# A change to a kernel

A Trainium2 kernel in raw Bass. Each change is traced through the code before it is run; then its result is given, and at the end why.

## The inputs

From the reference program:

~~~python
D_MODEL = 2048
BATCH = 1
SEQ = 256
DEPTH = 2
DEC_BATCH = 8
DEC_SEQ = 4
PAST_LEN = 2048
PAGE_SIZE = 128
ATTN_WIDTH = D_MODEL // 2
HG_WIDTH = D_MODEL // 4
CONV_WIDTH = D_MODEL // 4
MIX_WIDTH = ATTN_WIDTH + HG_WIDTH + CONV_WIDTH
HEAD_DIM = 64
N_Q_HEADS = ATTN_WIDTH // HEAD_DIM
N_KV_HEADS = N_Q_HEADS // 4
Q_PER_KV = N_Q_HEADS // N_KV_HEADS
KV_WIDTH = N_KV_HEADS * HEAD_DIM
WINDOW = 128
ROPE_THETA = 500000.0
ROT_DIM = HEAD_DIM // 4
ATTN_SCALE = HEAD_DIM ** -0.5
NEG_BIG = -1e30
HG_DV = 128
HG_HEADS = HG_WIDTH // HG_DV
HG_DK = 128
HG_KEY = HG_HEADS * HG_DK
HG_CHUNK = 64
LB_TINY = 1e-30
CONV_K = 3
D_FF = -(-8 * D_MODEL // (3 * 256)) * 256
NORM_EPS = 1e-6
IN_SIZES = (ATTN_WIDTH, KV_WIDTH, KV_WIDTH,
            HG_KEY, HG_KEY, HG_WIDTH, HG_WIDTH,
            CONV_WIDTH, CONV_WIDTH, CONV_WIDTH)
IN_WIDTH = sum(IN_SIZES)
kernel_name = "hymba_swa_hgrn2_shortconv_decode_step"
_drawn_inputs = setup_inputs
def setup_inputs(seed: int = 0) -> dict:
    key = jax.random.key(seed)
    ks = jax.random.split(key, 17)
    f32 = jnp.float32
    win_buf = min(WINDOW, PAST_LEN)
    nrm = lambda k, shape, s: jax.random.normal(k, shape, f32) * s
    return {
        "x_prompt": nrm(ks[0], (BATCH, SEQ, D_MODEL), 1.0),
        "x_sample": nrm(ks[1], (DEC_BATCH, DEC_SEQ, D_MODEL), 1.0),
        "cache_attn_k": nrm(ks[2], (DEPTH, DEC_BATCH, win_buf, N_KV_HEADS, HEAD_DIM), 1.0),
        "cache_attn_v": nrm(ks[3], (DEPTH, DEC_BATCH, win_buf, N_KV_HEADS, HEAD_DIM), 1.0),
        "state_hgrn": nrm(ks[4], (DEPTH, DEC_BATCH, HG_HEADS, HG_DK, HG_DV), 0.5),
        "state_conv": nrm(ks[5], (DEPTH, DEC_BATCH, CONV_K - 1, CONV_WIDTH), 1.0),
        "w_in": nrm(ks[6], (DEPTH, D_MODEL, IN_WIDTH), D_MODEL ** -0.5),
        "attn_sink": nrm(ks[7], (DEPTH, N_Q_HEADS), 1.0),
        "hgrn_lower_bounds": nrm(ks[8], (DEPTH, HG_KEY), 0.1),
        "hgrn_norm": 1.0 + nrm(ks[9], (DEPTH, HG_HEADS, HG_DV), 0.02),
        "conv_w": nrm(ks[10], (DEPTH, CONV_K, CONV_WIDTH), CONV_K ** -0.5),
        "w_out": nrm(ks[11], (DEPTH, MIX_WIDTH, D_MODEL), MIX_WIDTH ** -0.5),
        "norm_mix": 1.0 + nrm(ks[12], (DEPTH, D_MODEL), 0.02),
        "norm_ffn": 1.0 + nrm(ks[13], (DEPTH, D_MODEL), 0.02),
        "w_gate_up": nrm(ks[14], (DEPTH, D_MODEL, 2 * D_FF), D_MODEL ** -0.5),
        "w_down": nrm(ks[15], (DEPTH, D_FF, D_MODEL), D_FF ** -0.5),
        "norm_final": 1.0 + nrm(ks[16], (D_MODEL,), 0.02),
    }
def setup_inputs(seed=0):
    import zlib
    import numpy as np
    out = dict(_drawn_inputs(seed))
    spreads = {}
    factors = {'attn_sink': 2.998, 'hgrn_norm': 6.808, 'norm_ffn': 2.948, 'norm_final': 2.899}
    for name, (base, spread) in spreads.items():
        noise = np.random.default_rng([zlib.crc32(name.encode()), seed]).standard_normal(out[name].shape)
        drawn = base * np.exp(spread * noise) if base else spread * noise
        out[name] = __import__('jax').numpy.asarray(drawn.astype(out[name].dtype))
    for name, factor in factors.items():
        out[name] = (out[name] * factor).astype(out[name].dtype)
    return out
~~~

## The kernel

This version passes the check below. Parts that the changes do not touch are left out, as marked.

~~~python
from contextlib import ExitStack
import concourse.bass as bass
from concourse import mybir
ALU = mybir.AluOpType
ACT = mybir.ActivationFunctionType
AX = mybir.AxisListType
F32 = mybir.dt.float32
F32R = mybir.dt.float32r
P = 128
D_MODEL = 2048
SEQ = 256
DEPTH = 2
DEC_BATCH, DEC_SEQ = 8, 4
SAMP = DEC_BATCH * DEC_SEQ
TOK = SEQ + SAMP
# ... lines 16 to 18 left out
HG_HEADS, HG_D = 4, 128
# ... lines 20 to 25 left out
NEG_BIG = -1e30
ATTN_SCALE = HEAD_DIM ** -0.5
HG_SCALE = HG_D ** -0.5
KC = D_MODEL // P
IN_TILES = 40
SLAB_K, SLAB_N = 4, 256
FF_TILES = D_FF // P
FF_PART = (24, 20)
# ... lines 34 to 40 stand in the diff
UP_SLABS = [f // 2 * 2 * (KC // SLAB_K) for f in FF_PART]
UP_GROUPS = [f for f in FF_PART]
DOWN_SLABS = [KC // 2 * (f // SLAB_K) for f in FF_PART]
DOWN_GROUPS = KC // 2
# ... lines 45 to 47 left out
STORED = (0, 2, 6, 10, 14, KC)
SUB = 2
AWAKE = 23
COPIES = P // SAMP
NEW_STATE = ((0, 0), (1, 0), (2, 0), (3, P))
CACHE_PART = 2 * DEPTH * DEC_BATCH // (DEPTH * HG_HEADS)
HALVES = [1 << i for i in range(7)]
MASKED = (1, 2, 3, 4)
C_COS, C_SIN, C_ROT, C_ID, C_MASKP, C_HM, C_MC, C_MN, C_SM, C_VM, C_LB = range(11)
C_WIDTH = (TOK, TOK, P, P, 3 * P, P, P, SAMP, SAMP, DEC_BATCH, DEPTH * DEPTH)
C_AT = [sum(C_WIDTH[:i]) for i in range(len(C_WIDTH) + 1)]
P_GAIN, P_LB, P_HN, P_CW, P_SP, P_SS = range(6)
P_WIDTH = ((2 * DEPTH + 1) * KC, DEPTH * HG_HEADS, DEPTH * HG_HEADS, DEPTH * CONV_K * 4, DEPTH * N_Q, DEPTH * N_KV)
P_AT = [sum(P_WIDTH[:i]) for i in range(len(P_WIDTH) + 1)]
class Steps:
# ... lines 63 to 65 left out
    def step(self, name):
        assert self.names[self.n % len(self.names)] == name, (name, self.names[self.n % len(self.names)])
# ... lines 68 to 75 left out
def build(nc, wstream, x_in, consts, params, conv_buf, kt_cache, v_cache, caches, s_cache,
          y_out, kp_out, vp_out, ks_out, vs_out, caches_out, hp_out, hs_out, cv_out):
    ctx = ExitStack()
    with ctx:
        def sem(name):
            return ctx.enter_context(nc.semaphore(name))
        place = [nc.sbuf_base + (-nc.sbuf_base) % 32]
        def size(shape):
            n = 4
            for d in shape[1:]:
                n *= d
            return n + (-n) % 32
        def sb(name, shape, dt=F32):
            t = nc.alloc_sbuf_tensor_at(name, shape, dt, offset=place[0])
            place[0] += size(shape)
            assert place[0] <= nc.sbuf_usable_end, (name, place[0], nc.sbuf_usable_end)
            return t
        def area(nbytes):
            at = place[0]
            place[0] += nbytes
            assert place[0] <= nc.sbuf_usable_end, (place[0], nc.sbuf_usable_end)
            return [at, at + nbytes]
        def sub(where, name, shape, dt=F32):
            t = nc.alloc_sbuf_tensor_at(name, shape, dt, offset=where[0])
# ... lines 100 to 124 stand in the diff
        over = [wide[0], wide[0] + size([P, Q0, TOK])]
        ah = sub(over, "ah", [P, 8, TOK], F32R)
        al = sub(over, "al", [P, 8, TOK], F32R)
# ... lines 128 to 158 stand in the diff
        sig_q = sub(u, "sig_q", [P, TOK])
        sig_g = sub(u, "sig_g", [P, TOK])
        gate = sub(u, "gate", [P, TOK])
        f = sub(u, "f", [P, TOK])
        q = sub(u, "q", [P, TOK])
        osq = sub(u, "osq", [P, TOK])
        qk = sub(t, "qk", [P, 3, 2, TOK])
        tot = sub(t, "tot", [P, TOK])
        AT = sub(t, "AT", [P, 3, P])
# ... lines 168 to 178 stand in the diff
        over = [tail[0], temp[1]]
        up = sub(over, "up", [P, 4, UPW])
        yc = sub(over, "yc", [P, 4, UPW - 2])
# ... lines 182 to 199 stand in the diff
        cbuf = sub(t, "cbuf", [P, 4, 2 * DEC_BATCH])
        free = pj[:, 0:Q0, :].rearrange("p (a b) t -> p a b t", b=4)
        q_partner, k_partner = free[:, :, 0:2, :], free[:, 0:2, 2, :]
        gp = [ctx.enter_context(nc.psum_tensor(f"gp{i}", [P, 512], F32)) for i in range(4)]
        mb = [ctx.enter_context(nc.psum_tensor(f"mb{i}", [P, 512], F32)) for i in range(4)]
# ... lines 205 to 221 stand in the diff
            return qk[:, (1, 0, 2)[i % 3], 1, :]
        TOT_AT = [None, 0, 144, 216, 248, 264, 272, 276]
        def lev_t(i):
            return f[:, 0:TOK] if i == 0 else tot[:, TOT_AT[i]:TOT_AT[i] + (TOK if i < 3 else SEQ) // (1 << i)]
        xg = nc.alloc_sbuf_tensor_at("xg", [P, KC, TOK], F32, offset=xh_at)
        def pcol(i, k):
            return par[:, bass.ds(P_AT[i] + k, 1)]
# ... lines 229 to 231 left out
        ones_set = sem("ones_set")
# ... lines 233 to 235 left out
        hi_ready = sem("hi_ready")
# ... lines 237 to 258 left out
        hv = Steps(sem("hgrn_vector"), ["l2", "qz", "l3", "base", "e1", "l4", "e2", "l5", "e3", "l6", "l7", "l8",
                                        "e4", "bs", "e1s", "ssa", "ssb", "ri", "o1", "o2", "ml"])
        hs = Steps(sem("hgrn_sigmoids"), ["sig_f", "sig_nf", "sig_q", "sig_g"])
        ha = Steps(sem("hgrn_scalar"), ["vt", "far", "kt", "X", "hp", "osq", "osb", "root", "mh"])
        hp = Steps(sem("hgrn_gpsimd"), ["vst", "gate", "vm"])
# ... lines 264 to 267 left out
        h_store = sem("hgrn_state_stored")
        cvv = Steps(sem("conv_vector"), ["pad", "u", "us", "w0", "w1", "w2", "cm", "cms", "ml"])
# ... lines 270 to 273 left out
        av = Steps(sem("attn_vector"), ["sc0", "mx0", "mm0", "nm0", "ds0", "den0", "rec0", "p0"]
                   + ["sc1", "mx1", "mm1", "nm1", "ds1", "den1", "rec1", "p1", "al0"]
                   + ["sc2", "mx2", "mm2", "nm2", "ds2", "den2", "rec2", "p2", "al1"]
                   + ["sc3", "mx3", "mm3", "nm3", "ds3", "den3", "rec3", "p3", "al2", "al3"]
                   + ["ssn", "smx", "smm", "snm", "sds", "sden", "srec", "sp", "asb", "sal"])
# ... lines 279 to 284 left out
        rv = Steps(sem("rotary_vector"), ["sin", "cos", "rot", "sin1", "cos1", "rot1"])
# ... lines 286 to 297 left out
        mix_hi, mix_lo = (mh, ah), (ml, al)
        def hgrn_over(eng, l):
            for s in (ho, hv, ha, hs, hp, ht):
                eng.wait_ge(s.sem, s.before(l * HG_HEADS + HG_HEADS))
            apart(eng)
        def hgrn_stored(eng, l):
            eng.wait_ge(h_store, l * (32 * HG_HEADS) + (32 * HG_HEADS + 32))
# ... lines 305 to 309 left out
        def _(sp):
            def load(n, slot, src):
                sp.wait_ge(lo_ready, n + 1)
                sp.dma_start(raw[slot][:], wstream[bass.ds(src, 1)].rearrange("s p (c n) -> p (s c) n", c=SLAB_K)
                             ).then_inc(raw_ready[slot], 16)
# ... lines 315 to 325 left out
        def _(a):
            a.dma_start(par[:], params).then_inc(par_loaded, 16)
# ... lines 328 to 330 left out
                a.sem_inc(s.sem, s.start)
            a.sem_inc(h_store, 32)
            def hi(n4, s):
# ... lines 334 to 340 stand in the diff
                for c in range(2):
                    m = a.activation(xh[:, bass.ds(2 * j + c, 1), :], x[:, bass.ds(2 * j + c, 1), :], ACT.Copy,
                                     scale=pcol(P_GAIN, tn * KC + 2 * j + c))
                m.then_inc(xh_new, 1)
            def times_gain(c):
                a.activation(xg[:, bass.ds(c, 1), :], x[:, bass.ds(c, 1), :], ACT.Copy,
                             scale=pcol(P_GAIN, 2 * DEPTH * KC + c)).then_inc(xg_ready, 1)
            def last_pair():
                a.activation(one_col[:, 0:1], eps[:], ACT.Sqrt)
                for c in range(2):
                    a.wait_ge(x_last, c + 1)
                    a.activation(gs[:, c, :], x[:, KC - 2 + c, :], ACT.Square).then_inc(sq_last, 1)
                root(2 * DEPTH)
                for c in range(2):
                    times_gain(KC - 2 + c)
            def root(tn):
                a.wait_ge(ms_ready, tn + 1)
                a.activation(rootx[:], mb[3][:, 0:TOK], ACT.Sqrt, bias=eps[:]).then_inc(root_ready, 1)
            def sigmoids(T, h, used):
                for name, dst, src, sgn in (("sig_f", sig_f, HF, 1.0), ("sig_nf", sig_nf, HF, -1.0),
# ... lines 361 to 363 left out
                    a.activation(dst[:], pj[:, bass.ds(src + h, 1), :].rearrange("p o t -> p (o t)"), ACT.Sigmoid,
                                 scale=sgn).then_inc(hs.sem, hs.step(name))
                    yield
            def swapped_keys(l, gg):
                a.wait_ge(rv.sem, rv.at(l, "rot"))
                a.wait_ge(hp.sem, hp.before(l * HG_HEADS + HG_HEADS))
                a.wait_ge(at.sem, at.before(2 * l + gg))
                apart(a)
                a.activation(krx[0:64, :], pj[64:128, KV + gg, :], ACT.Copy)
                a.activation(krx[64:128, :], pj[0:64, KV + gg, :], ACT.Copy).then_inc(aa.sem, aa.step("krx"))
            def hgrn(T, h, l, last):
# ... lines 375 to 378 left out
                a.activation(vk[:, 0:2, :], mb[2][:, 0:256].rearrange("p (m e) -> p m e", m=2), ACT.Copy)
                a.activation(xs[P - SAMP:P, :], mb[2][P - SAMP:P, 256:384], ACT.Copy)
                a.activation(vks[:, 0, :], mb[2][:, 256:384], ACT.Copy).then_inc(ha.sem, ha.step("vt"))
# ... lines 382 to 401 left out
                a.activation(AT[:, 1, :], mb[3][:, 384:512], ACT.Copy).then_inc(ha.sem, ha.step("far"))
                a.activation(vk[:, 2:4, :], two(mb[3][:, 0:256]), ACT.Copy)
                a.activation(vks[:, 1, :], mb[3][:, 256:384], ACT.Copy).then_inc(ha.sem, ha.step("kt"))
                a.wait_ge(ht.sem, ht.at(T, "X"))
                a.activation(xs[0:P - SAMP, :], mb[0][0:P - SAMP, 384:512], ACT.Copy).then_inc(ha.sem, ha.step("X"))
# ... lines 407 to 410 left out
                a.activation(s2[:], mb[3][:, 0:P], ACT.Copy).then_inc(ha.sem, ha.step("hp"))
# ... lines 412 to 414 left out
                a.activation(osb[:], mb[0][:, 0:TOK], ACT.Copy).then_inc(ha.sem, ha.step("osb"))
# ... lines 416 to 418 left out
                a.activation(osq[:], mb[3][:, 0:TOK], ACT.Sqrt, bias=eps[:]).then_inc(ha.sem, ha.step("root"))
# ... lines 420 to 424 left out
                a.activation(mh[:, bass.ds(h, 1), :].rearrange("p o t -> p (o t)"), osb[:], ACT.Copy
                             ).then_inc(ha.sem, ha.step("mh"))
                a.wait_ge(ha.sem, ha.at(T, "hp"))
                a.dma_start(hp_out[bass.ds(T, 1)].rearrange("o d e -> d (o e)"), s2[:]).then_inc(h_store, 16)
                a.wait_ge(hv.sem, hv.at(T, "ssb"))
                a.dma_start(hs_out[bass.ds(T, 1)].rearrange("o d b e -> d (o b) e"), s0[:]).then_inc(h_store, 16)
                yield
            def conv(T):
# ... lines 433 to 443 left out
                a.activation(ah[:, 0:4, :], pj[:, CB:CB + 4, :], ACT.Copy).then_inc(cva.sem, cva.step("hi"))
                yield
            def attn(T, gg, l):
# ... lines 447 to 464 left out
                def queries():
                    a.wait_ge(rv.sem, rv.at(l, ("rot", "rot1")[gg]))
                    a.wait_ge(ap_.sem, ap_.at(T, "qs0"))
                    for g in range(2):
                        for i in range(4):
                            half = 64 * (i % 2)
                            at_ = 16 * g + DEC_SEQ * i
# ... lines 472 to 474 left out
                def out_hi(u):
                    a.wait_ge(at.sem, at.at(T, f"pv{u}"))
                    a.activation(out[:, 4 + u, 0:SEQ], mb[2][:, 0:SEQ], ACT.Copy).then_inc(aa.sem, aa.step(f"ah{u}"))
# ... lines 478 to 483 left out
                a.activation(vnt[:], mb[3][0:SAMP, 0:P], ACT.Copy).then_inc(aa.sem, aa.step("kvt"))
# ... lines 485 to 506 left out
                a.activation(pts[:], mb[2][:, 0:256].rearrange("p (g r) -> p g r", g=2), ACT.Copy)
                a.activation(ptn[:], mb[2][0:SAMP, 256:512].rearrange("p (g r) -> p g r", g=2), ACT.Copy
# ... lines 509 to 511 left out
                a.activation(out[:, 4:8, SEQ:TOK], asb[:], ACT.Copy).then_inc(aa.sem, aa.step("sah"))
                yield
            def group(n4, s0, m, fills=(), ready=LEAD):
                for s in range(m):
                    if s + LEAD >= ready:
                        hi(n4, s0 + s + LEAD)
                    for fill in fills:
                        next(fill, None)
            def ffn_part(l, n4, g, part):
                def pair(i):
# ... lines 522 to 529 left out
                    a.wait_ge(group_out, g + i * 2 + 4)
                    apart(a)
                    a.activation(fh[:, bass.ds(2 * i, 2), :], fa[:], ACT.Copy).then_inc(fh_ready, 1)
                if part == 0:
# ... lines 534 to 540 stand in the diff
            a.activation(lbt[:, 2, :], lbt[:, 1, :], ACT.Exp).then_inc(lb_exp, 1)
            for j in range(KC // 2):
                if j % 2 == 0:
                    hi(0, j // 2)
                a.wait_ge(x_loaded[j // 2], 16)
                for c in range(2 * j, 2 * j + 2):
                    m = a.activation(xh[:, c, :], x[:, c, :], ACT.Copy, scale=par[:, P_AT[P_GAIN] + c:P_AT[P_GAIN] + c + 1])
                m.then_inc(xh_new, 1)
            def first_squares():
                for j in range(KC // 2):
# ... lines 551 to 553 left out
            for l in range(DEPTH):
# ... lines 555 to 569 left out
                opening = sigmoids(l * HG_HEADS, 0, lambda name: a.wait_ge(
# ... lines 571 to 576 left out
                def head(h, last):
                    fill = hgrn(l * HG_HEADS + h, h, l, last)
# ... lines 579 to 602 left out
                for part in range(2):
# ... lines 604 to 606 left out
                    k = FF_PART[part] // SLAB_K
# ... lines 608 to 631 left out
        def _(v):
            v.sem_inc(lo_ready, RING)
            v.sem_inc(group_out, 2)
            for s in (ho, hv, cvv, av, rv):
                v.sem_inc(s.sem, s.start)
# ... lines 637 to 643 stand in the diff
                    if s + LEAD >= ready:
                        lo(n4, s0 + s + LEAD)
                    for fill in fills:
                        next(fill, None)
            def used(n4, s):
                v.wait_ge(slab_used, n4 * RING + (s + RING))
            def scale_lo(tn, j):
                v.wait_ge(xh_new, tn * (KC // 2) + j + 1)
                for c in range(2):
                    xc = bass.ds(2 * j + c, 1)
                    m = v.scalar_tensor_tensor(xl[:, xc, :], x[:, xc, :], pcol(P_GAIN, tn * KC + 2 * j + c),
                                               xh[:, xc, :].bitcast(F32), ALU.mult, ALU.subtract)
                m.then_inc(xl_new, 1)
            def finish_rstd(tn):
                v.wait_ge(root_ready, tn + 1)
                v.reciprocal(rstd[:], rootx[:]).then_inc(rstd_ready, 1)
                v.wait_ge(rstd_ready, tn + 1)
                apart(v)
            def out_proj(bank, tile):
                for c in range(2):
                    m = v.tensor_tensor(pj[:, bass.ds(tile + c, 1), :].rearrange("p o t -> p (o t)"),
                                        gp[2 * bank + c][:, 0:TOK], rstd[:], ALU.mult)
                m.then_inc(group_out, 1)
            def out_add(bank, j):
                for c in range(2):
                    xc = x[:, bass.ds(2 * j + c, 1), :].rearrange("p o t -> p (o t)")
                    m = v.tensor_tensor(xc, gp[2 * bank + c][:, 0:TOK], xc, ALU.add)
                m.then_inc(group_out, 1)
            def last_add(n4, s):
                for c in range(2):
# ... lines 674 to 677 left out
                    xc = x[:, KC - 2 + c, :]
                    v.tensor_tensor(xc, gp[2 + c][:, 0:TOK], xc, ALU.add).then_inc(x_last, 1)
            def half_masks(l):
                for i in MASKED:
                    b = ident.rearrange("p (b j) -> p b j", j=2 * HALVES[i])[:, :, 0:HALVES[i]]
                    m = v.tensor_reduce(half_mask[i][:], b, AX.X, ALU.add)
                if l == 0:
                    v.tensor_reduce(rot_sign[:], rot, AX.X, ALU.add)
                    v.tensor_reduce(sel[:], ident.rearrange("p (g t) -> p t g", t=SAMP), AX.X, ALU.add)
                    for i in range(COPIES):
                        v.tensor_copy(own[SAMP * i:SAMP * (i + 1), :], const(C_VM)[0:SAMP, 2 * i:2 * i + 2])
                    pair = const(C_MN).rearrange("p (g k j) -> p g k j", k=2, j=DEC_SEQ)
                    v.tensor_tensor(new_mask[:, 1, :].rearrange("p (g j) -> p g j", j=DEC_SEQ), pair[:, :, 0, :],
                                    pair[:, :, 1, :], ALU.max)
                    for k in range(2):
# ... lines 693 to 698 stand in the diff
                    v.wait_ge(masks_made, 2)
                    m = v.scalar_tensor_tensor(sink_s[:], sinks[:, :, 1], kv_row[:, 1:2], sink_s[:], ALU.add, ALU.max)
                m.then_inc(masks_made, 1)
                v.wait_ge(masks_made, l + 3)
                apart(v)
            def q_tiles(gg):
                at_ = Q0 + 4 * gg
                return pj[:, at_:at_ + 4, :].rearrange("p (a b) t -> p a b t", b=2), q_partner[:, 2 * gg:2 * gg + 2]
# ... lines 707 to 732 left out
            def opening(T, h):
                v.wait_ge(ht.sem, ht.last(T, "X"))
                v.wait_ge(hv.sem, hv.last(T, "l8"))
                v.wait_ge(hs.sem, hs.at(T, "sig_nf"))
                v.tensor_scalar(lev_k(0), sig_nf[:], oml[:, bass.ds(T, 1)], None, ALU.mult)
# ... lines 738 to 743 left out
                v.tensor_scalar(f[:], sig_f[:], oml[:, bass.ds(T, 1)], lbc[:, bass.ds(T, 1)], ALU.mult, ALU.add
# ... lines 745 to 750 left out
                v.tensor_tensor(strided(first, 1, (TOK - 1, 2), (2, TOK // 2)),
                                strided(first, 1, (3 * TOK - 1, 2), (2, TOK // 2)),
                                strided(f[:], 0, (1, 2), (2, TOK // 2)), ALU.mult).then_inc(ho.sem, ho.step("l1"))
            def level(T, i):
# ... lines 755 to 760 left out
                v.tensor_tensor(strided(new, h, (TOK - h, 2), (2 * h, n), (1, h)),
                                strided(old, h, (TOK - h, 2), (2 * h, n), (1, h)),
                                strided(t_, 0, (1, 2), (2, n), (0, h)), ALU.mult)
                v.tensor_copy(strided(new, 0, (TOK + h, 2), (2 * h, n), (1, h)),
                              strided(old, 0, (TOK + h, 2), (2 * h, n), (1, h))).then_inc(hv.sem, hv.step(f"l{i + 1}"))
# ... lines 766 to 769 left out
            def near(T, i, bank):
                h = HALVES[i]
# ... lines 772 to 774 left out
                v.copy_predicated(AT[:, 0:3:2, :].rearrange("p m (b j) -> p m b j", b=n)[:, :, :, h:2 * h],
                                  half_mask[i][:].bitcast(mybir.dt.uint32).unsqueeze(1).unsqueeze(3)
# ... lines 777 to 779 left out
            def hgrn(T, h, l, last):
                v.wait_ge(hv.sem, hv.before(T))
                v.wait_ge(ht.sem, ht.last(T, "out"))
# ... lines 783 to 789 stand in the diff
                v.wait_ge(ht.sem, ht.at(T, "base"))
                level(T, 2)
                yield
                yield
                v.tensor_tensor(strided(AT[:, 0, :], 0, (2 * P, 2), (2, P // 2), (1, 2)),
                                strided(mb[0][:], 0, (P, 2), (2, P // 2), (2 * P + 1, 2)),
                                strided(const(C_HM), 0, (0, 2), (2, P // 2), (1, 2)), ALU.mult
# ... lines 797 to 823 left out
                v.wait_ge(ht.sem, ht.at(T, "X"))
                v.tensor_tensor(sel[own_rows, :].rearrange("p (i r) -> p i r", r=2),
                                strided(mb[1][own_rows, :], 256 + SAMP, (2, SAMP // 2), (SAMP + 1, 2)),
# ... lines 827 to 841 left out
                def new_state(name, groups):
                    v.wait_ge(ht.sem, ht.at(T, "ss"))
                    for i in groups:
                        bank, at_ = NEW_STATE[i]
# ... lines 846 to 867 left out
                v.wait_ge(ha.sem, ha.at(T, "mh"))
                v.tensor_tensor(ml[:, bass.ds(h, 1), :].rearrange("p o t -> p (o t)"), osb[:],
                                mh[:, bass.ds(h, 1), :].rearrange("p o t -> p (o t)").bitcast(F32), ALU.subtract
                                ).then_inc(hv.sem, hv.step("ml"))
                yield
            def conv(T):
# ... lines 874 to 916 left out
                v.tensor_tensor(al[:, 0:4, :], pj[:, CB:CB + 4, :], ah[:, 0:4, :].bitcast(F32), ALU.subtract
                                ).then_inc(cvv.sem, cvv.step("ml"))
                yield
                yield
            def attn(T, gg, l):
# ... lines 922 to 957 left out
                def out_lo(u):
                    v.wait_ge(aa.sem, aa.at(T, f"ah{u}"))
# ... lines 960 to 998 left out
                v.tensor_scalar(sts[:, 5, :], sts[:, 0, :], sink_s[:, T:T + 1], None, ALU.max).then_inc(av.sem, av.step("smm"))
# ... lines 1000 to 1002 left out
                v.tensor_scalar(sts[:, 2, :], sts[:, 1, :], sink_s[:, T:T + 1], None, ALU.add).then_inc(av.sem, av.step("sds"))
# ... lines 1004 to 1029 left out
            def ffn_part(l, n4, part, pair0):
                def one(i):
# ... lines 1032 to 1048 left out
                    v.tensor_tensor(fl[:, bass.ds(2 * i, 2), :], fa[:], fh[:, bass.ds(2 * i, 2), :].bitcast(F32),
                                    ALU.subtract).then_inc(fl_ready, 1)
# ... lines 1051 to 1078 left out
            def lower_bounds():
# ... lines 1080 to 1083 left out
                lb_step(v.reciprocal(lbt[:, 3, 0:nh], lbt[:, 0, 0:nh]))
                for l in range(DEPTH):
                    cur = lbt[:, 1, l * nh:(l + 1) * nh]
                    lb_step(v.memset(cur, 0.0))
                    for j in range(1, l + 1):
                        lb_step(v.tensor_tensor(cur, cur, lbt[:, 2, j * nh:(j + 1) * nh], ALU.add))
                    lb_step(v.tensor_tensor(cur, cur, lbt[:, 3, 0:nh], ALU.mult))
                    lb_step(v.tensor_scalar(oml[:, l * nh:(l + 1) * nh], cur, -1.0, 1.0, ALU.mult, ALU.add))
                    lb_step(v.tensor_scalar(lbc[:, l * nh:(l + 1) * nh], cur, LB_TINY, None, ALU.max))
            for l in range(DEPTH):
# ... lines 1094 to 1117 left out
                    lower_bounds()
                    in_groups(2)
                else:
                    in_groups(0, norm=True)
# ... lines 1122 to 1128 stand in the diff
                group(n4 + 6, 2, 2)
                used(n4 + 6, 4)
                out_proj(0, 12)
                group(n4 + 6, 4, 4)
                used(n4 + 6, 8)
                out_proj(1, 14)
                def head(h, last):
                    fill = hgrn(l * HG_HEADS + h, h, l, last)
# ... lines 1137 to 1145 left out
                with v.Fori(0, HG_HEADS - 1) as h:
                    head(h, False)
                head(HG_HEADS - 1, True)
# ... lines 1149 to 1177 left out
                for part in range(2):
                    ffn_part(l, n4, part, pair0)
                    pair0 += FF_PART[part] // 2
                    n4 += UP_SLABS[part] // RING
                    k = FF_PART[part] // SLAB_K
# ... lines 1183 to 1203 left out
                v.wait_ge(xg_ready, STORED[i + 1])
                v.tensor_tensor(x[:, part, :], xg[:, part, :],
                                rstd[:].unsqueeze(1).to_broadcast([P, STORED[i + 1] - STORED[i], TOK]), ALU.mult
                                ).then_inc(y_ready, 1)
# ... lines 1208 to 1214 stand in the diff
            for s in (hp, cvp, ap_):
                e.sem_inc(s.sem, s.start)
            PER = 1 + KC
            def squares_start(tn):
                e.memset(acc2[:], 0.0).then_inc(sq_new, 1)
            def squares(tn, j):
                xs = x[:, bass.ds(2 * j, 2), :] if not isinstance(j, int) else x[:, 2 * j:2 * j + 2, :]
                apart(e)
                e.tensor_tensor(sq2[:], xs, xs, ALU.mult).then_inc(sq_new, 1)
                e.wait_ge(sq_new, tn * PER + 2 * j + 2)
                e.tensor_tensor(acc2[:], acc2[:], sq2[:], ALU.add).then_inc(sq_new, 1)
                e.wait_ge(sq_new, tn * PER + 2 * j + 3)
            def rotary_partners(l):
                T = l * HG_HEADS + HG_HEADS - 2
# ... lines 1229 to 1231 left out
                e.wait_ge(hp.sem, hp.at(T - 1, "vm"))
# ... lines 1233 to 1238 left out
            def hgrn(T, h, l, last):
# ... lines 1240 to 1242 left out
                e.tensor_copy(vst[:, 0:TOK], pj[:, bass.ds(HI + h, 1), :].rearrange("p o t -> p (o t)"))
                e.tensor_copy(vst[:, TOK:].rearrange("p (i t) -> p i t", i=COPIES - 1),
                              pj[:, bass.ds(HI + h, 1), SEQ:TOK].to_broadcast([P, COPIES - 1, SAMP])
# ... lines 1246 to 1250 left out
                rows = bass.ds(T * CACHE_PART, CACHE_PART)
                e.dma_start(caches_out[rows], caches[rows, DEC_SEQ:, :]).then_inc(cache_moved, 16)
                e.dma_start(s0[:], s_cache[bass.ds(T, 1)].rearrange("o d b e -> d (o b) e")).then_inc(h_load, 16)
# ... lines 1254 to 1261 left out
                e.tensor_tensor(vm[:], vks[:, 0:1, :].to_broadcast([P, DEC_BATCH // COPIES, P]),
                                own[:].unsqueeze(2).to_broadcast([P, DEC_BATCH // COPIES, P]), ALU.mult).then_inc(hp.sem, hp.step("vm"))
            def conv(T):
                e.dma_start(cbuf[:], conv_buf[bass.ds(T, 1)].rearrange("o p c j -> p (o c) j")).then_inc(c_load, 16)
# ... lines 1266 to 1273 left out
                e.dma_start(cv_out[bass.ds(T, 1)].rearrange("o p c j -> p (o c) j"), cnew[:]).then_inc(c_store, 16)
                e.wait_ge(c_store, T * 16 + 16)
                e.sem_inc(cvp.sem, cvp.step("stored"))
            def attn(T, gg, l):
# ... lines 1278 to 1286 left out
                e.wait_ge(rv.sem, rv.at(l, ("rot", "rot1")[gg]))
# ... lines 1288 to 1291 left out
                e.dma_start(kct[gg][:], kt_cache[bass.ds(T, 1)].rearrange("o p b s -> p (o b) s")).then_inc(a_load[0], 16)
                e.dma_start(vct[gg][:], v_cache[bass.ds(T, 1)].rearrange("o s b d -> s (o b) d")).then_inc(a_load[1], 16)
# ... lines 1294 to 1309 left out
            for j in range(KC // 2):
# ... lines 1311 to 1313 left out
                e.tensor_tensor(acc2[:], acc2[:], first_sq[:, 2 * j:2 * j + 2, :], ALU.add).then_inc(sq_added, 1)
            e.wait_ge(sq_added, KC // 2)
            e.sem_inc(sq_new, KC)
# ... lines 1317 to 1358 left out
            e.wait_ge(cache_moved, 16 * DEPTH * HG_HEADS)
        @block.tensor
        def _(t):
# ... lines 1362 to 1364 left out
            def group(n4, s0, m, g, bank, mov, fill=None, halves=True, last=False):
                t.wait_ge(group_out, g + 1)
                for s in range(m):
                    slot = (s0 + s) % RING
                    mov(s)
                    t.wait_ge(lo_ready, n4 * RING + (s0 + s + 1 + RING))
# ... lines 1371 to 1392 left out
            def from_x(tn):
                def mov(s, k=None):
                    if k is None:
                        t.wait_ge(xl_new, tn * (KC // 2) + 2 * (s + 1))
# ... lines 1397 to 1413 left out
            def mean_square(tn):
                t.wait_ge(sq_new, (tn + 1) * (1 + KC))
                t.matmul(mb[3][:, 0:TOK], mean_x[:], acc2[:, 0, :], start=True, stop=False)
                t.matmul(mb[3][:, 0:TOK], mean_x[:], acc2[:, 1, :], start=False, stop=True).then_inc(ms_ready, 1)
            def last_mean_square():
                t.wait_ge(sq_new, 2 * DEPTH * (1 + KC) + KC - 1)
# ... lines 1420 to 1425 left out
            def hgrn(T, h, l):
# ... lines 1427 to 1484 left out
                for i in range(3):
# ... lines 1486 to 1489 left out
                    at_ = 256 + ((1, 2, 0)[i]) * SAMP
                    mm = t.matmul(mb[1][own_rows, at_:at_ + SAMP], lev_k(left)[:, SEQ:TOK], right[:, SEQ:TOK],
                                  start=True, stop=True)
                mm.then_inc(ht.sem, ht.step("X"))
# ... lines 1494 to 1497 left out
                t.wait_ge(hp.sem, hp.at(T, "vm"))
                t.wait_ge(hv.sem, hv.at(T, "e4"))
                t.wait_ge(ha.sem, ha.at(T, "far"))
                t.wait_ge(ha.sem, ha.at(T, "X"))
# ... lines 1502 to 1516 left out
                t.matmul(mb[3][:, 0:TOK], mean_h[:], osq[:], start=True, stop=True).then_inc(ht.sem, ht.step("norm"))
                yield
            def attn(T, gg, l):
                t.wait_ge(group_out, attn_in(l))
                if gg == 0:
                    t.wait_ge(hv.sem, hv.last(l * HG_HEADS + HG_HEADS, "ssb"))
                    t.wait_ge(ha.sem, ha.last(l * HG_HEADS + HG_HEADS, "root"))
                t.wait_ge(av.sem, av.before(T))
                t.wait_ge(aa.sem, aa.before(T))
                def score(u):
                    if u:
                        t.wait_ge(av.sem, av.at(T, f"sc{u - 1}"))
                    else:
                        t.wait_ge(rv.sem, rv.at(l, ("rot", "rot1")[gg]))
# ... lines 1531 to 1574 left out
                for r in range(2):
                    for keys in (kct[gg], None):
                        for g in range(4):
# ... lines 1578 to 1580 left out
                            else:
                                at_ = 2 * P + r * SAMP
                                mm = t.matmul(mb[0][rows, at_:at_ + SAMP], qs[:, b, :], pj[:, KV + gg, SEQ:TOK],
# ... lines 1584 to 1601 left out
                for b in range(DEC_BATCH):
                    for g in range(2):
                        rows = slice(64 * g, 64 * g + 64)
                        mm = t.matmul(mb[1][rows, 16 * b:16 * b + 16], vct[gg][:, b, rows],
# ... lines 1606 to 1612 stand in the diff
                n4 = l * (SLABS // RING)
                g = l * GROUPS
                xin = from_x(l * 2)
                if l == 0:
# ... lines 1617 to 1636 left out
                with t.Fori(0, HG_HEADS) as h:
                    fill = hgrn(l * HG_HEADS + h, h, l)
# ... lines 1639 to 1650 left out
                def half_a(s):
                    if s == 0:
                        t.wait_ge(hv.sem, hv.before(l * HG_HEADS + HG_HEADS))
# ... lines 1654 to 1699 left out
def constants():
# ... lines 1701 to 1710 left out
        for part in (0, half):
# ... lines 1712 to 1718 left out
    own = np.where(i[None, :] <= i[:, None], 0.0, NEG_BIG)
# ... lines 1720 to 1751 left out
        for part in range(2):
# ... lines 1753 to 1815 left out
~~~

## The check

Each version is built for the chip and then run in the instruction-level simulator with its race detector on. The run must end, and the outputs must be finite and agree with the reference within bounds. A version can fail by a data race, a semaphore race, a deadlock, NaN or inf, wrong values, a read of memory that it has not written, or a refusal by the build. The simulator fills memory that was never written with NaN and refuses most reads of bytes that still belong to an earlier tile.

## Change 1, to the kernel above

~~~diff
--- before.py
+++ after.py
@@ -34,7 +34,9 @@
 RING = 4
 LEAD = 2
 LINE = 256
-ODD_AT = 4 * RING * SLAB_N + LINE // 8
+BEHIND = 48
+PITCH = 320
+IN = (BEHIND - 32) // 4
 HQ, HF, HI, HG, Q0, Q1, KV, CB, CC, CH = (4 * i for i in range(10))
 IN_SLABS, IN_GROUPS = IN_TILES // 2 * (KC // SLAB_K), IN_TILES // 2
 OUT_SLABS, OUT_GROUPS = KC // 2 * 2, KC // 2
@@ -100,25 +102,49 @@
             where[0] += size(shape)
             assert where[0] <= where[1], name
             return t
-        lbt = sb("lbt", [P, 4, DEPTH * HG_HEADS])
-        assert place[0] % LINE == 0
         x = sb("x", [P, KC, TOK])
+        par = sb("par", [P, P_AT[-1]])
+        own = sb("own", [P, DEC_BATCH // COPIES])
+        assert place[0] % LINE == 32
+        def rows_of(tile, n, pitch=PITCH):
+            v = tile[:, IN:IN + (n - 1) * pitch + TOK]
+            return bass.AP(v.tensor, v.offset, [v.ap[0], (pitch, n), (1, TOK)])
+        def gap(tile, i, n=32, skip=0):
+            at_ = IN + i * PITCH + TOK + skip
+            return tile[:, at_:at_ + n]
+        def gaps(tile, i, n):
+            v = gap(tile, i)
+            return bass.AP(v.tensor, v.offset, [v.ap[0], (PITCH, n), (1, 32)])
         xh_at = place[0]
-        xh = sb("xh", [P, KC, TOK], F32R)
-        xl = sb("xl", [P, KC, TOK], F32R)
+        xh_rows = sb("xh", [P, KC * PITCH], F32R)
+        xl_rows = sb("xl", [P, KC * PITCH], F32R)
+        xh, xl = rows_of(xh_rows, KC), rows_of(xl_rows, KC)
+        small = nc.alloc_sbuf_tensor_at("small", [P, KC * PITCH], F32, offset=place[0] - KC * PITCH * 4)
+        qz = gaps(small, 0, DEC_BATCH)
+        lbt = gap(small, 8).rearrange("p (k n) -> p k n", k=4)
+        half_mask = {1: gap(small, 9), 2: gap(small, 10, 16), 3: gap(small, 10, 8, 16), 4: gap(small, 10, 4, 24)}
+        sel = gap(small, 11)
+        sink_s, one_col = gap(small, 12, 2 * DEPTH), gap(small, 12, 2, 8)
+        oml, lbc = gap(small, 12, DEPTH * HG_HEADS, 16), gap(small, 12, DEPTH * HG_HEADS, 24)
+        rot_sign, eps = gap(small, 13, 1), gap(small, 13, 1, 8)
         mh_at = place[0]
-        mh = sb("mh", [P, 8, TOK], F32R)
-        ml = sb("ml", [P, 8, TOK], F32R)
+        m_rows = sb("mhl", [P, IN + 16 * TOK], F32R)
+        m_all = rows_of(m_rows, 16, TOK)
+        mh, ml = m_all[:, 0:8, :], m_all[:, 8:16, :]
         first_sq = nc.alloc_sbuf_tensor_at("first_sq", [P, KC, TOK], F32, offset=mh_at)
         raw = [sb(f"raw{i}", [P, SLAB_K, SLAB_N]) for i in range(RING)]
-        assert place[0] % LINE == 0 and TOK * 4 % LINE == LINE // 2
-        wsp = sb("wsp", [P, ODD_AT + 4 * RING * SLAB_N], F32R)
-        sel = sb("sel", [P, SAMP])
+        new_mask = sb("new_mask", [P, 3, SAMP // 2])
         assert place[0] % LINE == 0
-        wide = area(2 * max(FF_PART) * TOK * 4)
-        ffn = list(wide)
-        fh = sub(ffn, "fh", [P, max(FF_PART), TOK], F32R)
-        fl = sub(ffn, "fl", [P, max(FF_PART), TOK], F32R)
+        wsp = sb("wsp", [P, 2 * RING * SLAB_K * SLAB_N], F32R)
+        kv_row = sb("kv_row", [P, 2])
+        assert place[0] % LINE == 32
+        wide = area(55296)
+        temp = area(21504)
+        f_rows = max(FF_PART) * PITCH
+        ffn = [wide[0], temp[1]]
+        fh_rows = sub(ffn, "fh", [P, f_rows], F32R)
+        fl_rows = sub(ffn, "fl", [P, f_rows], F32R)
+        fh, fl = rows_of(fh_rows, max(FF_PART)), rows_of(fl_rows, max(FF_PART))
         mix = list(wide)
         pj = sub(mix, "pj", [P, IN_TILES, TOK])
         tail = list(mix)
@@ -128,31 +154,20 @@
         over = [wide[0] + size([P, HI + 3, TOK]), wide[0] + size([P, HG, TOK])]
         krx = sub(over, "krx", [P, TOK])
         UPW = 2 + SEQ + 6 * DEC_BATCH
-        temp = area(23 * 1024 - 32)
+        cst_at = place[0]
         cst = sb("cst", [P, C_AT[-1]])
-        par = sb("par", [P, P_AT[-1]])
+        place[0] = cst_at + 4 * C_AT[C_MN]
+        mean_h = sb("mean_h", [P, P])
         mean_x = sb("mean_x", [P, P])
-        mean_h = sb("mean_h", [P, P])
-        kv_row = sb("kv_row", [P, 2])
-        eps = sb("eps", [P, 1])
-        own = sb("own", [P, DEC_BATCH // COPIES])
-        qz = sb("qz", [P, DEC_BATCH, SAMP])
-        rot_sign = sb("rot_sign", [P, 1])
-        half_mask = {i: sb(f"half_mask{i}", [P, P // (2 * HALVES[i])]) for i in MASKED}
-        new_mask = sb("new_mask", [P, 3, SAMP // 2])
-        sink_s = sb("sink_s", [P, 2 * DEPTH])
-        one_col = sb("one_col", [P, 2])
-        oml = sb("oml", [P, DEPTH * HG_HEADS])
-        lbc = sb("lbc", [P, DEPTH * HG_HEADS])
         rstd = sb("rstd", [P, TOK])
-        t = list(temp)
+        t = list(ffn)
+        sq2 = sub(t, "sq2", [P, 2, TOK])
+        acc2 = sub(t, "acc2", [P, 2, TOK])
+        rootx = sub(t, "rootx", [P, TOK])
         gb = sub(t, "gb", [P, 2, TOK])
         gs = sub(t, "gs", [P, 2, TOK])
         gw = sub(t, "gw", [P, 2, TOK])
         fa = sub(t, "fa", [P, 2, TOK])
-        sq2 = sub(t, "sq2", [P, 2, TOK])
-        acc2 = sub(t, "acc2", [P, 2, TOK])
-        rootx = sub(t, "rootx", [P, TOK])
         t, u = list(temp), list(tail)
         sig_f = sub(u, "sig_f", [P, TOK])
         sig_nf = sub(u, "sig_nf", [P, TOK])
@@ -168,11 +183,10 @@
         vst = sub(t, "vst", [P, SEQ + P])
         vk = sub(t, "vk", [P, 4, P])
         vks = sub(t, "vks", [P, 2, P])
-        t[0] = max(t[0], temp[0] + 14496)
+        assert t[0] == temp[0] + 14208
+        vm = sub(t, "vm", [P, DEC_BATCH // COPIES, P])
         s2 = sub(t, "s2", [P, P])
         s0 = sub(t, "s0", [P, DEC_BATCH, P])
-        vm = sub(t, "vm", [P, DEC_BATCH // COPIES, P])
-        xs = sub(t, "xs", [P, P])
         ks4 = sub(t, "ks4", [P, COPIES, SAMP])
         osb = sub(t, "osb", [P, TOK])
         assert tail[1] == temp[0]
@@ -182,18 +196,18 @@
         t = [over[0], temp[1]]
         sc = [sub(t, f"sc{i}", [P, 2, 3 * P]) for i in range(2)]
         pT = [sub(t, f"pT{i}", [P, 2, 3 * P]) for i in range(2)]
-        over = [[wide[0], wide[0] + size(ah.shape)], [xh_at, xh_at + size(xh.shape)]]
+        over = [[wide[0], wide[0] + size(ah.shape)], [xh_at, xh_at + 7 * PITCH * 4]]
         kct = [sub(o, f"kct{i}", [P, DEC_BATCH, WINDOW]) for i, o in enumerate(over)]
         vct = [sub(o, f"vct{i}", [P, DEC_BATCH, P]) for i, o in enumerate(over)]
         kvt = sub(t, "kvt", [P, 2, P])
         vnt = sub(t, "vnt", [SAMP, P])
-        assert t[0] <= temp[0] + 14496
         qs = sub(t, "qs", [P, DEC_BATCH, 2 * 4 * DEC_SEQ])
         t[0] = max(t[0], temp[0] + 15360)
         ss = sub(t, "ss", [P, 2, WINDOW + SAMP])
         pts = sub(t, "pts", [P, 2, P])
         ptn = sub(t, "ptn", [SAMP, 2, P])
         asb = sub(t, "asb", [P, 4, SAMP])
+        t[0] = max(t[0], temp[0] + 14208 + 1536 + size(s0.shape))
         st = [sub(t, f"st{i}", [P, 6, 4]) for i in range(2)]
         sts = sub(t, "sts", [P, 6, 2])
         cnew = sub(t, "cnew", [P, 4, 18])
@@ -205,17 +219,14 @@
         def const(i):
             return cst[:, C_AT[i]:C_AT[i + 1]]
         cos, sin, rot, ident = const(C_COS), const(C_SIN), const(C_ROT), const(C_ID)
+        xs = rot
         def strided(view, skip, *dims):
             return bass.AP(view.tensor, view.offset + skip, [view.ap[0], *dims])
-        def part_at(part, slot):
-            return (part * RING + slot) * 2 * SLAB_N
         def slab(part, slot):
-            return strided(wsp[:], part_at(part, slot), (ODD_AT, 2), (SLAB_N, 2), (1, SLAB_N))
-        def raw_slab(slot):
-            return raw[slot][:].rearrange("p (j q) n -> p q j n", q=2)
+            at_ = (part * RING + slot) * SLAB_K * SLAB_N
+            return wsp[:, at_:at_ + SLAB_K * SLAB_N].rearrange("p (k n) -> p k n", k=SLAB_K)
         def weights(part, slot, k, c):
-            at_ = k % 2 * ODD_AT + part_at(part, slot) + k // 2 * SLAB_N + c * P
-            return wsp[:, at_:at_ + P]
+            return slab(part, slot)[:, k, c * P:(c + 1) * P]
         def lev_q(i):
             return qk[:, (1, 0, 2)[i % 3], 0, :]
         def lev_k(i):
@@ -334,7 +345,7 @@
                 slot = s % RING
                 a.wait_ge(raw_ready[slot], (n4 + s // RING) * 16 + 16)
                 a.wait_ge(slab_used, n4 * RING + (s + 1))
-                a.activation(slab(0, slot), raw_slab(slot), ACT.Copy).then_inc(hi_ready, 1)
+                a.activation(slab(0, slot), raw[slot][:], ACT.Copy).then_inc(hi_ready, 1)
             def scale_hi(tn, j, g):
                 a.wait_ge(group_out, g)
                 apart(a)
@@ -534,7 +545,7 @@
                     pair(0)
                 with a.Fori(1 - part, FF_PART[part] // 2) as i:
                     pair(i)
-            a.wait_ge(ones_set, 5)
+            a.wait_ge(ones_set, 4)
             a.activation(one_col[:, 1:2], eps[:], ACT.Copy)
             a.wait_ge(par_loaded, 16)
             a.wait_ge(lb_steps, 2 * DEPTH)
@@ -637,7 +648,7 @@
             def lo(n4, s):
                 slot = s % RING
                 v.wait_ge(hi_ready, n4 * RING + (s + 1))
-                v.tensor_tensor(slab(1, slot), raw_slab(slot), slab(0, slot).bitcast(F32), ALU.subtract
+                v.tensor_tensor(slab(1, slot), raw[slot][:], slab(0, slot).bitcast(F32), ALU.subtract
                                 ).then_inc(lo_ready, 1)
             def group(n4, s0, m, fills=(), ready=LEAD):
                 for s in range(m):
@@ -693,6 +704,7 @@
                         m = v.tensor_reduce(kv_row[:, k:k + 1], pair[:, :, k, 0], AX.X, ALU.max)
                     m.then_inc(masks_made, 1)
                     v.wait_ge(masks_made, 1)
+                    v.memset(mean_h[:], 1.0 / HG_D)
                     sinks = par[:, P_AT[P_SS]:P_AT[P_SS] + 4 * DEPTH].rearrange("p (t k) -> p t k", k=2)
                     v.tensor_scalar(sin, sin, rot_sign[:, 0:1], -1.0, ALU.mult, ALU.mult)
                     v.tensor_scalar(sink_s[:], sinks[:, :, 0], kv_row[:, 0:1], None, ALU.add).then_inc(masks_made, 1)
@@ -783,7 +795,7 @@
                 level(T, 1)
                 v.wait_ge(hv.sem, hv.at(T, "l2"))
                 v.tensor_copy(ks4[:], lev_k(2)[:, SEQ:TOK].unsqueeze(1).to_broadcast([P, COPIES, SAMP]))
-                v.tensor_copy(strided(qz[:], 0, (SAMP + DEC_SEQ, DEC_BATCH), (1, DEC_SEQ)),
+                v.tensor_copy(strided(qz, 0, (PITCH + DEC_SEQ, DEC_BATCH), (1, DEC_SEQ)),
                               lev_q(2)[:, SEQ:TOK].rearrange("p (b j) -> p b j", j=DEC_SEQ)
                               ).then_inc(hv.sem, hv.step("qz"))
                 yield
@@ -1122,7 +1134,7 @@
                     with v.Fori(1, 3) as i:
                         in_groups(i)
                 v.wait_ge(const_loaded, 16)
-                v.wait_ge(ones_set, 5)
+                v.wait_ge(ones_set, 4)
                 half_masks(l)
                 group(n4 + 6, 0, 2)
                 opening(l * HG_HEADS, 0)
@@ -1208,7 +1220,6 @@
         @block.gpsimd
         def _(e):
             e.memset(mean_x[:], 1.0 / D_MODEL).then_inc(ones_set, 1)
-            e.memset(mean_h[:], 1.0 / HG_D).then_inc(ones_set, 1)
             e.memset(eps[:], NORM_EPS).then_inc(ones_set, 1)
             e.memset(new_mask[:], NEG_BIG).then_inc(ones_set, 1)
             e.memset(qz[:], 0.0).then_inc(ones_set, 1)
@@ -1606,7 +1617,7 @@
                                       pts[:, b // 4, 32 * (b % 4) + 16 * g:32 * (b % 4) + 16 * g + 16], start=False, stop=(b == DEC_BATCH - 1))
                 mm.then_inc(at.sem, at.step("pvs"))
                 yield
-            t.wait_ge(ones_set, 5)
+            t.wait_ge(ones_set, 4)
             for _ in range(AWAKE):
                 t.matmul(mb[0][:, 0:P], mean_x[:], mean_x[:], start=True, stop=True)
             for l in range(DEPTH):
~~~

### Trace

1. Hunks in order.
- Constants: `ODD_AT` goes; `BEHIND = 48`, `PITCH = 320`, so `IN = 4`.
- Allocation: `xh`, `xl`, `fh`, `fl` become rows of pitch 320; `qz`, `lbt`, `half_mask`, `sel`, `sink_s`, `one_col`, `oml`, `lbc`, `rot_sign`, `eps` move into the gaps of `xl`; `mh`/`ml` share a tile; `wsp` becomes contiguous; `temp` is 21504 B.
- `mean_h` lands on the tail of `cst`; the FFN and norm scratch follow `fl`.
- `vm`, `s2`, `s0`, `ks4`, `osb`, `st`, `cnew`, `cbuf` shift; `kct[1]`/`vct[1]` get a new bound; `xs = rot`.
- `slab`, `weights`, `hi`, `lo` lose the even/odd split; `ones_set` goes from 5 to 4; the `mean_h` memset moves to vector; the `qz` stride changes.

2. Asserts and space. The old assert after a 128 B `lbt` forces a start of 128 mod 256. New: `x` 18432, `par` 160 floats = 640, `own` 32, giving 800 mod 256 = 32, as asserted. `xh`, `xl` 20480 each keep 32. `m_rows` is 4612 floats = 18448, padded to 18464: 64. `raw` 16384 keeps 64, `new_mask` 192 gives 0, as asserted. `wsp` 32768 and `kv_row` 32 give 32, as asserted. Total: 19104 + 40960 + 18464 + 16384 + 192 + 32768 + 32 + 55296 + 21504 + 5888 + 512 + 512 + 1152 = 212768. The old total by the same count is 212816, and it fitted. The full `cst` ends at 5888 + 304, below the final end, so its transient assert holds as well.

3. Does a gap overlap a row? Row i is 4+320i to 292+320i; gap i is 292+320i to 324+320i, exactly up to the next row. Row 15 ends at 5092 of 5120. Gap 10 holds 16, 8 and 4 floats at 0, 16, 24. Gap 12 holds 0–4, 8–10, 16–24, 24–32. `lbt` is 4×8 = 32. No overlap. `xg` is contiguous over 18432 B at `xh_at` and ends inside the 20480 B of `xh`, so it misses the persistent smalls.

4. `qz`: the memset covers 8×32 floats; the copy writes element `b*(320+4)+j`, so row b, columns 4b..4b+3. The diagonal is right for b = 0, 3 and 7. The zeros stay because no printed instruction writes a gap of `xl` in bulk: `scale_lo` names one row of 288 at a time.

5. `fh`: 4+23*320+288 = 7652 of 7680. `fh`+`fl` take 61440 B, 6144 of them in `temp`. Then `sq2` is at temp+6144, `acc2` 8448, `rootx` 10752, `gb` 11904, `gs` 14208, `gw` 16512, `fa` 18816 to 21120, inside 21504.

6. Hgrn scratch: 6912+1152+1536+1536+2048+1024 = 14208, the assert. `vm` to 15232, `s2` to 15744, `s0` to 19840, `ks4` to 20352, `osb` to 21504, exactly `temp[1]`.

7. Do the norm buffers meet hgrn of the same layer? `vst` overlaps `acc2` and `rootx`. `vst` copies `pj` HI tiles, which `out_proj` made with `rstd`; `rstd` follows `finish_rstd`, which read `rootx` after the mean-square matmuls. Data dependence closes it. `opening` on vector also comes after `finish_rstd`.

8. Layer 1: `s0` now covers old `gs`/`gw`/`fa`, which it did not before. Its load is issued by gpsimd after the `vst` copies in program order, and those need layer 1's HI tiles, which come after layer 0's down projection and norm. `qk` over `fl` is ordered likewise: in-order matmul completion puts the down-projection reads before the first layer-1 result.

9. Attention layout: `up`/`yc` end at temp+544, `sc` 6688, `pT` 12832, `kvt` 13856, `vnt` 14368, `qs` 15392, `ss` 16672, `pts` 17696, `ptn` 18720, `asb` 19232; then `st` is pushed to 19840, `cnew` 20096, `cbuf` 20384–20640. `vnt` newly touches `vm` (14208 on). `vnt` is copied from PE's kvt transposes, issued after PE's hgrn reads of `vm`; TensorE matmuls complete in order. `qs` already overlapped `s2` and `s0`, so no new kind of store hazard arises there. The FFN buffers over `s2`/`s0` come later than those.

10. Is `cbuf` free? Formerly it lay over `vm`; now it overlaps `osb`, and `cnew` overlaps `ks4` and `osb`. `osb` is read last by the vector `ml` step and scalar `mh`. The wait before the `cbuf` load is in gpsimd's caller, which is left out. `hgrn_over` waits on all of `ho, hv, ha, hs, hp, ht` and would cover both; whether gpsimd calls it is not printed. This stays a risk.

11. FFN over conv's store: `fa` overlaps `cnew`. Gpsimd waits `c_store` in `conv`, then makes the squares that lead to `ms_ready` and `rstd`, which FFN needs. Ordered.

12. `mean_h` covers cst floats 1472–1600: `C_MN`, `C_SM`, `C_VM`, `C_LB`. Printed reads of `C_MN` and `C_VM` are under `if l == 0` and precede `v.wait_ge(masks_made, 1)`, then the memset. `const_loaded` is waited before `half_masks`, so the constant DMA cannot land over it. PE first reads `mean_h` at "norm", far behind `masks_made` and vector's `hv` steps. No read of `C_SM` is printed; a late one in a hidden line would meet `mean_h`'s bytes. That cannot be settled here.

13. `xs = rot`: printed reads of `rot` are the `rot_sign` reduce at `l == 0`. The first `xs` write is scalar's "vt". Scalar opens with head 0's sigmoids, and `sig_g` needs HG tile 12, made by `out_proj(0, 12)` after `half_masks` on vector. The opening's exact placement is left out, but that dependence orders it. Afterwards `xs` has its own bytes, with the old waits.

14. `slab` and `raw[slot][:]` are both [P, 4, 256]; `weights` picks row k, and the old `k % 2`, `k // 2` split gave the same k. Highest index is (4+3)*1024+1024 = 8192, the tile size.

15. `ones_set`: increments are mean_x, eps, new_mask, qz = 4; all three waits say 4. `kct[1]`+`vct[1]` need 8192 of 8960 B. `first_sq` takes 18432 of 18464. Scalar operands such as `eps` stay [P, 1] SBUF reads.

16. Weighing: sums, asserts, gaps and counts agree, and new overlaps close by data order where printed. The riskiest new access is the `cbuf`/`cnew` placement over `osb`, covered if `hgrn_over` guards it; next is `mean_h` over `C_SM`. The riskiest access that closes in print is `mean_h` over `C_MN`, by `v.wait_ge(masks_made, 1)`. The forecast is a pass, with a race at conv as the main alternative.

Verdict before the run: it passes the check (chance of passing: 74 in 100).

### Result

The version passed the check.

## Why change 1 passed

A near version failed with a data race:

~~~text
RaceCondition: Single-core race (core 0)
WRITE(st0_117) without proper synchronization with prior op READ(s0_97) that updates hgrn_state_stored to 160, but this WRITE only waited on hgrn_state_stored >= 128. The prior op is SDMA packets on HWDGE queue of Activation (qActDynamicHW) engines 0,1,2,3,4,5,6,7,8,9,10,11,12,13,14,15 (#12 on engine 0).
Prior Instruction I-609 : ACT DMACopy wait:S[hgrn_vector]>=102 out=[dt.float32@hs_out_set+393216:[[1024, 128], [1, 1024]]] in=[dt.float32@s0_97_set:[[1024, 128], [1, 1024]]] queue=qActDynamicHW mode=Copy oob_is_err=True cce_op=AluOpType.bypass single_packet=False ant_dge_precooked=True  update:S[hgrn_state_stored]+=16
[cut]
~~~

From that version to this one:

~~~diff
--- before.py
+++ after.py
@@ -208,4 +208,5 @@
         ptn = sub(t, "ptn", [SAMP, 2, P])
         asb = sub(t, "asb", [P, 4, SAMP])
+        t[0] = max(t[0], temp[0] + 14208 + 1536 + size(s0.shape))
         st = [sub(t, f"st{i}", [P, 6, 4]) for i in range(2)]
         sts = sub(t, "sts", [P, 6, 2])
~~~

The riskiest place is the scratch after `asb`. Before the change `s0` lay at temp+15008 to 19104, and `st0` began at temp+19232, clear of it. Putting `vm` ahead of `s2` and `s0` moves `s0` to temp+15744 to 19840. The attention chain still ends `asb` at temp+19232, so `st0` would fall inside `s0`.

`t[0] = max(t[0], temp[0] + 14208 + 1536 + size(s0.shape))` starts `st0` at temp+19840, the first byte after `s0`.

The near version lacks only that line. Its message names `WRITE(st0_117)` against the `hs_out` DMA reading `s0_97`. The offset 393216 is 3 × 131072, so T = 3, the last head of layer 0. The count starts at 32 and gains 32 per head, so the last stores reach 160; the write had waited only for 128.

The rule comes from the message: a compute engine's write over a DMA's source needs proper synchronization with that DMA, such as a wait for its full increment. The Trainium skill likewise says that only the full increment of a DMA's semaphore means completion. In the passing version `st0` shares no byte with `s0` and needs no such wait. It now lies over `ks4`, which compute engines use. Behaviour on a chip: not run.

The trace in hindsight. The forecast was right, but the trace did not name the line that mattered. Step 9 computed the decisive number, "`st` is pushed to 19840", without asking what would happen at temp+19232 or saying that `s0` ends at 19840. It discussed the store hazard only for `qs`. Step 2 has one false number: its old total of 212816 leaves out the 16 B that `size` pads onto `cst` (6192 to 6208), so the old total is 212832. The conclusion that the new layout is the smaller one stands. 

Step 10 rested on left-out waits for `cbuf` and `cnew`, and step 12 on unseen reads of `C_SM`; the passing run settles both for the check. Step 16 ranked those two as the risks and left out `st0` against the outgoing `s0` store.

To carry over. When scratch buffers are repacked, recompute the end of any buffer that a DMA is still storing, and check that each small tile of the next phase shares no byte with it or is ordered after the store, as by a wait for the store's full count.
